# A change to a kernel

A Trainium2 kernel in raw Bass. Each change is traced through the code before it is run; then its result is given, and at the end why.

## The inputs

From the reference program:

~~~python
D_MODEL = 2048
BATCH = 1
SEQ = 256
DEPTH = 1
HEAD_DIM = 64
N_HEADS_SWA = 16
N_KV_SWA = 2
N_HEADS_FOX = 16
WINDOW = 128
BLOCK = 128
D_FF = 5632
CONV_WIDTH = 3
EPS = 1e-6
D_SWA = N_HEADS_SWA * HEAD_DIM
D_KV_SWA = N_KV_SWA * HEAD_DIM
D_FOX = N_HEADS_FOX * HEAD_DIM
D_MIX = D_SWA + D_FOX
D_IN = D_SWA + 2 * D_KV_SWA + 3 * D_FOX + N_HEADS_FOX
MIX_WIDTH = D_MODEL
HEAD_DIM_2 = 128
SB_HEADS = 8
SB_WIDTH = SB_HEADS * HEAD_DIM_2
SB_BLOCK = 128
GLA_HEADS = 4
GLA_HEAD_V = HEAD_DIM_2
GLA_HEAD_K = HEAD_DIM_2 // 2
GLA_WIDTH = GLA_HEADS * GLA_HEAD_V
GLA_KEY_WIDTH = GLA_HEADS * GLA_HEAD_K
GLA_GATE_RANK = 16
GLA_GATE_TAU = 16.0
GLA_CHUNK = 64
SGU_GROUPS = 4
SGU_WIDTH = MIX_WIDTH - SB_WIDTH - GLA_WIDTH
SGU_GROUP_DIM = SGU_WIDTH // SGU_GROUPS
SGU_CHUNK = 128
N_MIX_HEADS = MIX_WIDTH // HEAD_DIM_2
N_MEM = 256
XA_HEADS = 4
XA_HEAD_DIM = 128
XA_WIDTH = XA_HEADS * XA_HEAD_DIM
IN_WIDTH = sum(IN_SPLITS)
_drawn_inputs = setup_inputs
def setup_inputs(seed=0):
    out = dict(first_inputs(seed))
    for name, value in second_inputs(seed + 1).items():
        if name != "x":
            out[name + "_2"] = value
    return out
def setup_inputs(seed=0):
    import zlib
    import numpy as np
    out = dict(_drawn_inputs(seed))
    spreads = {}
    factors = {'conv_b': 3.208,
     'norm_mix_2': 5.144,
     'b_gla_gate_2': 7.893,
     'sgu_norm_2': 8.0,
     'b_sgu_2': 6.186,
     'out_norm_2': 8.0,
     'norm_xattn_2': 8.0,
     'norm_mem_2': 8.0,
     'final_norm_2': 2.76}
    for name, (base, spread) in spreads.items():
        noise = np.random.default_rng([zlib.crc32(name.encode()), seed]).standard_normal(out[name].shape)
        drawn = base * np.exp(spread * noise) if base else spread * noise
        out[name] = __import__('jax').numpy.asarray(drawn.astype(out[name].dtype))
    for name, factor in factors.items():
        out[name] = (out[name] * factor).astype(out[name].dtype)
    return out
~~~

## The kernel

This version passes the check below. Parts that the changes do not touch are left out, as marked.

~~~python
from contextlib import ExitStack
import concourse.bass as bass
from concourse import mybir
F32 = mybir.dt.float32
F32R = mybir.dt.float32r
BF16 = mybir.dt.bfloat16
I32 = mybir.dt.int32
ALU = mybir.AluOpType
ACT = mybir.ActivationFunctionType
AX = mybir.AxisListType.X
P = 128
S = 256
NB = S // P
D = 2048
KC = D // P
EPS = 1e-6
BIG = 1e30
HD = 64
NH = 16
D_SWA = NH * HD
# ... lines 21 to 34 left out
W = 512
PIECE = 1024
SLOTS = 4
KVF = 272
PLAN = (
# ... lines 40 to 45 left out
FIRST_PIECE = [sum(n for _, n in PLAN[:g]) for g in range(len(PLAN) + 1)]
GROUP = {}
for _g, (_name, _n) in enumerate(PLAN):
    GROUP.setdefault(_name, []).append(_g)
# ... lines 50 to 57 stand in the diff
PIECE_AT = [AT.get(g, 0) for g, (_, n) in enumerate(PLAN) for _ in range(n)]
for _name, _before in (("w_down", "w_up"),):
# ... lines 60 to 68 left out
READER = [GROUP[n][0] for n in ("q_a", "w_out_a", "w_up", "gla_qk", "xk", "w_out2", "xq")]
# ... lines 70 to 74 left out
def build(nc, A, out):
    with ExitStack() as ctx:
        def sem(name):
            return ctx.enter_context(nc.semaphore(name))
# ... lines 79 to 87 left out
        ident = keep("ident", [P, P])
# ... lines 89 to 98 left out
        stat = keep("stat", [P, 4 * 64])
        idle = ones[:, :].bitcast(BF16)
        part_sq = keep("part_sq", [P, NB, 8])
        x_row = keep("x_row", [P, S])
        keep("spacer", [P, 16])
        hT_hi, hT_lo = region([("hT_hi", [P, KC, S], F32R), ("hT_lo", [P, KC, S], F32R)])
# ... lines 105 to 117 stand in the diff
        k_dup = work[:, :, 0:256].rearrange("p b (v d n) -> p b v d n", v=2, d=2)
        _, sT_hi, sT_lo = region([("sT_after", [P, NB, D], F32), ("sT_hi", [P, 8, S], F32R), ("sT_lo", [P, 8, S], F32R)])
        _, mix_gain = region([("mix_gain_after", [P, 11776], F32), ("mix_gain", [P, D], F32)])
# ... lines 121 to 123 left out
        with ExitStack() as scope:
            def loc(name, shape, dt=F32):
                return scope.enter_context(nc.sbuf_tensor(name, shape, dt))
            mix2 = loc("mix2", [P, NB, D])
            with ExitStack() as inner:
                def part(name, shape, dt=F32):
                    return inner.enter_context(nc.sbuf_tensor(name, shape, dt))
# ... lines 131 to 179 left out
            with ExitStack() as inner:
                def part(name, shape, dt=F32):
                    return inner.enter_context(nc.sbuf_tensor(name, shape, dt))
# ... lines 183 to 185 left out
        bank = [ctx.enter_context(nc.psum_tensor(f"bank{i}", [P, 512], F32)) for i in range(4)]
        upper = ctx.enter_context(nc.psum_tensor("upper", [P, 4, 512], F32))
        bank += [upper[:, i, :] for i in range(4)]
        raw_loaded = [sem(f"raw_loaded{i}") for i in range(SLOTS)]
        hi_ready, lo_ready, mm_done = sem("hi_ready"), sem("lo_ready"), sem("mm_done")
        banks_free = sem("banks_free")
# ... lines 192 to 196 left out
        fr_loaded, fr_split_hi, fr_split_lo, fr_done = sem("fr_loaded"), sem("fr_split_hi"), sem("fr_split_lo"), sem("fr_done")
        ident_ready, pool_ready, dve_ready = sem("ident_ready"), sem("pool_ready"), sem("dve_ready")
        rows_T, tables_ready, first_row = sem("rows_T"), sem("tables_ready"), sem("first_row")
        k_T, lf_ready, lf_cleared = [sem(n) for n in ("k_T", "lf_ready", "lf_cleared")]
        squares, mean_ready, root_ready, rstd_ready, scaled = (
# ... lines 202 to 208 stand in the diff
                             "probs_T", "probsT_copied", "pv_done", "out_done")]
        gain_loaded, y_scaled, x_added = sem("gain_loaded"), sem("y_scaled"), sem("x_added")
        sq_first, mul_first, sums_ready = sem("sq_first"), sem("mul_first"), sem("sums_ready")
        up_scaled = sem("up_scaled")
# ... lines 213 to 217 left out
        swa_mean, swa_root, swa_rstd = sem("swa_mean"), sem("swa_root"), sem("swa_rstd")
# ... lines 219 to 229 left out
        xs_done, xmax_done, xneg_done, xexp_done, xrecip_done, xnorm_done, xpT_done, xpT_copied, xo_done, xo_hi, xo_lo = [
            sem(n) for n in ("xs_done", "xmax_done", "xneg_done", "xexp_done", "xrecip_done", "xnorm_done", "xpT_done",
                             "xpT_copied", "xo_done", "xo_hi", "xo_lo")]
        x_factors = sem("x_factors")
        stored, x_gained, first_block = sem("stored"), sem("x_gained"), sem("first_block")
# ... lines 235 to 240 stand in the diff
            return (sT_hi[:, c, :], sT_lo[:, c, :]) if c < 8 else (hT_hi[:, c, :], hT_lo[:, c, :])
        def head_factor(b, c):
            return stat[:, 4 + 2 * b + c // 2:5 + 2 * b + c // 2]
        def wide(t, s, kcs, w, at=0):
            return t[:, s, at:at + kcs * w].rearrange("p (k n) -> p k n", k=kcs)
        def broadcast(ap, shape):
            return ap.unsqueeze(2).broadcast_to(shape)
# ... lines 248 to 253 left out
        def evacuated(g, off=0):
            return EVACUATIONS[g + 1] + off
# ... lines 256 to 270 left out
            def group(src, col, g, i=None, step=0, pieces=(2,) * 8, w=W):
                row = 0
                for j, kcs in enumerate(pieces):
                    load(src, row, kcs, col, w, FIRST_PIECE[g] + j, i, step)
                    row += kcs * P
# ... lines 276 to 353 left out
        def _(pool):
            pool.memset(ident[:, :], 0.0).then_inc(ident_ready, 1)
            pool.wait_ge(ident_ready, 1)
# ... lines 357 to 364 stand in the diff
            pool.iota(distm[:, 128:384], [[-1, 256]], base=128, channel_multiplier=1, allow_small_or_imprecise_dtypes=True).then_inc(pool_ready, 1)
            pool.wait_ge(x_loaded[3], 16)
# ... lines 367 to 373 left out
            pool.affine_select(out=eye_f[:, :], in_=eye_f[:, :], compare_op=ALU.not_equal, fill=1.0, base=0,
                               pattern=[[-1, NH]], channel_multiplier=1).then_inc(pool_ready, 1)
            for t, fill in ((distm, BIG), (foxm, -BIG)):
                pool.affine_select(out=t[:, 0:128], in_=t[:, 0:128], compare_op=ALU.is_ge, fill=fill, base=0,
                                   pattern=[[-1, 128]], channel_multiplier=1).then_inc(pool_ready, 1)
                pool.affine_select(out=t[:, 128:384], in_=t[:, 128:384], compare_op=ALU.is_ge, fill=fill, base=128,
                                   pattern=[[-1, 256]], channel_multiplier=1).then_inc(pool_ready, 1)
            pool.wait_ge(pool_ready, 11)
            pool.affine_select(out=eye_f[:, :], in_=eye_f[:, :], compare_op=ALU.not_equal, fill=1.0, base=-32,
# ... lines 383 to 394 stand in the diff
            pool.wait_ge(mm_done, FIRST_PIECE[GROUP["gla_qk"][0]])
# ... lines 396 to 421 left out
        def _(act):
            def split(u, i=None, step=0, n=None):
                if u >= TOTAL:
                    return
                s = u % SLOTS
                n = n or piece_size(u)
                act.wait_ge(raw_loaded[s], 16 * (u // SLOTS + 1) + (0 if i is None else i * (16 * step // SLOTS)))
                if 0 <= u - FIRST_PIECE[GROUP["kv_a"][0]] < 4:
                    act.wait_ge(f_loaded[u - FIRST_PIECE[GROUP["kv_a"][0]]], 16)
                if u >= SLOTS:
                    act.wait_ge(mm_done, u - SLOTS + 1 + (0 if i is None else i * step))
                at = place(u, i, step)
                act.activation(w_hi[:, s, at:at + n], raw[:, s, 0:n], ACT.Copy).then_inc(hi_ready, 1)
# ... lines 435 to 447 left out
            def out_of(g, b):
                return bank[2 * (g % 2) + b][:, :]
            def copy_out(dst, g, b=0, func=ACT.Copy, scale=1.0):
                act.activation(dst, out_of(g, b), func, scale=scale).then_inc(banks_free, 1)
            def warm(k, func):
                act.wait_ge(dve_ready, 1)
                act.activation(stat[:, 240 + k:241 + k], ones[:, 0:1], func)
# ... lines 455 to 510 left out
            split(8)
# ... lines 512 to 560 stand in the diff
                o, factor = out_of(1, 0), st(0)[:, 0:1]
                for d in range(2):
                    act.activation(k_dup[:, 0, :, d, :], o[:, 0:P].rearrange("p (v n) -> p v n", v=2), ACT.Copy, scale=factor)
                act.activation(va[:, 0, :], o[:, P:2 * P], ACT.Copy, scale=factor)
                act.activation(fz[:, 0, :], o[:, 256:KVF], ACT.Copy, scale=factor).then_inc(banks_free, 1)
            def first_values(g):
                e = GROUP["v_b"].index(g)
                act.wait_ge(banks_free, evacuated(g - 1))
                copy_out(vb[:, 0, W * e:W * (e + 1)], g, scale=st(0)[:, 0:1])
# ... lines 570 to 580 left out
            def out_phase(chunks):
                at = GAIN_AT["grp"]
                for c in chunks:
                    if c % 2 == 0:
                        act.wait_ge(tr_done, (KC + c) // 2 + 1)
                    ins = act.activation(out_t(c)[0], bank[pair_bank(1, c // 2)][:, c % 2 * S:(c % 2 + 1) * S], ACT.Copy,
                                         scale=gains[:, at + c:at + c + 1])
# ... lines 588 to 611 stand in the diff
            split(early + 8)
            out_phase(range(8, KC))
# ... lines 614 to 881 left out
        def _(dve):
            def split(u, i=None, step=0, n=None):
                if u >= TOTAL:
                    return
                s = u % SLOTS
                n = n or piece_size(u)
                dve.wait_ge(hi_ready, u + 1 + (0 if i is None else i * step))
                at = place(u, i, step)
                dve.tensor_tensor(w_lo[:, s, at:at + n], raw[:, s, 0:n], w_hi[:, s, at:at + n].bitcast(F32),
                                  ALU.subtract).then_inc(lo_ready, 1)
# ... lines 892 to 905 left out
            def out_of(g, b):
                return bank[2 * (g % 2) + b][:, :]
# ... lines 908 to 948 left out
            def rows_out(dst, g, b):
                dve.tensor_tensor(dst, out_of(g, b).rearrange("p (a n) -> p a n", n=S),
                                  x_row[:, :].unsqueeze(1).broadcast_to([P, 2, S]), ALU.mult).then_inc(banks_free, 1)
# ... lines 952 to 965 left out
            dve.wait_ge(squares, 4)
            total_squares(0, 2)
            dve.tensor_scalar(st(0), st(0), 1.0 / D, EPS, ALU.mult, ALU.add).then_inc(mean_ready, 1)
            split(9)
# ... lines 970 to 1032 stand in the diff
                    dve.wait_ge(row_spread, 1)
                    dve.tensor_copy(x_row[:, :], bank[7][:, 0:S]).then_inc(row_ready, 1)
# ... lines 1035 to 1037 left out
            def keys_values():
# ... lines 1039 to 1044 left out
                dve.wait_ge(banks_free, evacuated(1))
                dve.tensor_tensor(fz[:, :, :], fz[:, :, :], bf[:, :].unsqueeze(1).broadcast_to([P, NB, 16]), ALU.add).then_inc(f_z, 1)
            def second_queries(j):
                if j == 1:
# ... lines 1049 to 1063 stand in the diff
                    dve.tensor_copy(conv[:, :, :].rearrange("p a b -> p (a b)"), bank[4][:, 0:4 * 2 * FFT]).then_inc(conv_ready, 1)
                    dve.tensor_copy(gains[:, KC:GAIN_ROWS], bank[4][:, 4 * 2 * FFT + KC:4 * 2 * FFT + GAIN_ROWS]).then_inc(tables_ready, 1)
                if j == 6:
                    dve.wait_ge(f_cum, 1)
# ... lines 1068 to 1088 stand in the diff
            def out_phase(chunks):
                at = GAIN_AT["grp"]
                for c in chunks:
                    if c % 2 == 0:
                        dve.wait_ge(hiT_done, (KC + c) // 2 + 1)
                    dve.scalar_tensor_tensor(out=out_t(c)[1], in0=bank[pair_bank(1, c // 2)][:, c % 2 * S:(c % 2 + 1) * S],
# ... lines 1095 to 1102 stand in the diff
                if name == "v_b":
                    token_out(vb[:, 1, W * e:W * (e + 1)], g, 0)
# ... lines 1105 to 1128 stand in the diff
            dve.wait_ge(sums_ready, n_sums[0])
            dve.tensor_scalar(half_stat(1), half_stat(1), 1.0 / D_SWA, EPS, ALU.mult, ALU.add).then_inc(mean_ready, 1)
            dve.wait_ge(root_ready, 2)
            dve.reciprocal(half_stat(1), half_stat(1)).then_inc(rstd_ready, 1)
# ... lines 1133 to 1596 left out
        def _(pe):
            def three(o, l_hi, l_lo, r_hi, r_lo, start, stop):
                pe.matmul(o, l_hi, r_hi, start=start, stop=False, skip_group_check=True)
                pe.matmul(o, l_hi, r_lo, start=False, stop=False, skip_group_check=True)
                return pe.matmul(o, l_lo, r_hi, start=False, stop=stop, skip_group_check=True)
            def group(g, mode, i=None, step=0, kcs=(2,) * 8, a_hi=hT_hi, a_lo=hT_lo, first=None, ahead=4, chunks=False, side=None):
                u = FIRST_PIECE[g]
                pair = 2 * (g % 2)
                if g >= 2:
                    pe.wait_ge(banks_free, evacuated(g - 2) + (0 if i is None else i * (4 if step else 0)))
                k = 0
                total = sum(kcs)
                for j, n in enumerate(kcs):
                    s = (u + j) % SLOTS
                    pe.wait_ge(lo_ready, u + j + 1 + (0 if i is None else i * step))
                    at = place(u + j, i, step)
                    hi, lo = wide(w_hi, s, n, W, at), wide(w_lo, s, n, W, at)
# ... lines 1614 to 1695 left out
            def table_rows():
# ... lines 1697 to 1699 left out
                for c in range(4):
                    pe.transpose(bank[4][:, c * 2 * FFT:(c + 1) * 2 * FFT], conv_rows[:, c, :], ident[0:2 * FFT, 0:2 * FFT])
# ... lines 1702 to 1708 stand in the diff
                pe.matmul(bank[6][:, 16:32], tri[:, :], lf2[:, 1, 0:16], start=False, stop=True)
# ... lines 1710 to 1770 stand in the diff
                def both(j):
# ... lines 1772 to 1776 left out
            def second_queries(j):
                if j == 1:
                    key_rows()
                if j == 3:
# ... lines 1781 to 1787 stand in the diff
            group(0, "T", first=0, ahead=2, side=lambda j: first_chunks(j // 2 + 1) if j in (0, 2, 4) else None)
            keys_values()
            group(2, "T", side=second_queries)
            def out_phase(quads):
                for q in quads:
                    if q == 0:
                        pe.wait_ge(banks_free, evacuated(READER[1] - 2))
                    if q == 2:
                        pe.wait_ge(loT_done, KC + 4)
                    if q in (0, 2, 4):
                        pe.wait_ge(scaled, 2 * (q // 2) + 2)
# ... lines 1799 to 1805 left out
            def out_piece(g, j, k0):
                u, pair = FIRST_PIECE[g] + j, 2 * (g % 2)
                pe.wait_ge(lo_ready, u + 1)
                hi, lo = wide(w_hi, u % SLOTS, 2, W), wide(w_lo, u % SLOTS, 2, W)
                for c in range(2):
                    k = k0 + 2 * j + c
                    pe.wait_ge(loT_done, KC + max(k + 1, 4))
                    a_hi, a_lo = out_t(k)
                    for b in range(NB):
                        ins = three(bank[pair + b][:, :], a_hi[:, b * P:(b + 1) * P], a_lo[:, b * P:(b + 1) * P],
# ... lines 1816 to 1837 stand in the diff
                for j in range(4):
                    out_piece(g, j, 8)
            for g in GROUP["w_out"]:
                pe.wait_ge(banks_free, evacuated(g - 2))
# ... lines 1842 to 2105 left out
~~~

## The check

Each version is built for the chip and then run in the instruction-level simulator with its race detector on. The run must end, and the outputs must be finite and agree with the reference within bounds. A version can fail by a data race, a semaphore race, a deadlock, NaN or inf, wrong values, a read of memory that it has not written, or a refusal by the build. The simulator fills memory that was never written with NaN and refuses most reads of bytes that still belong to an earlier tile.

## Change 1, to the kernel above

~~~diff
--- before.py
+++ after.py
@@ -50,8 +50,8 @@
 TOTAL = FIRST_PIECE[-1]
 EVACUATIONS = [sum(0 if name == "w_out_a" else 2 for name, _ in PLAN[:g]) for g in range(len(PLAN) + 1)]
 DOWN = [2] * 20 + [1] * 4
-EARLY = {25: 1, 27: 1, 29: 1, 31: 1, 32: 1, 33: 1, 34: 1}
-SPLITS = ({24: 3, 26: 4, 28: 5, 30: 6, 32: 7}, {25: 3, 27: 4, 29: 5, 31: 6, 33: 7})
+PAIRS = NH
+LATE = range(12, PAIRS)
 ROOM = 64
 STATIONARY = ("q_a", "q_b", "k_b", "w_up", "gla_qk", "sb_q", "sb_k", "xk", "xq")
 AT = {g: 16 for name in STATIONARY for g in GROUP[name]}
@@ -105,13 +105,13 @@
         (y_all,) = region([("y_all", [P, 4, D], F32)])
         ffn_gain, y_tok = y_all[:, 0, :], (y_all[:, 3, :], y_all[:, 1, :])
         hold = ctx.enter_context(nc.sbuf_tensor("h_place", [P, 2 * KC * S], F32))
-        (work, _, qaT, _, ka2, va, qbT, kbT, vb, eye2, eye_f, distm, foxm, probs, probsT, biased, sink, sink8,
+        (work, _, qaT, _, ka2, va, qbT, kbT, vb, eye2, eye_f, distm, foxm, probs, probsT, biased, sink, sink_neg,
          bf, fz, fm, fa, lf2, c8, cT2, gain_rows, conv_rows, junk, junk_d) = region([
-             ("work", [P, NB, D], F32), ("sT_place", [P, D], F32), ("qaT", [P, 8, S], F32), ("ka_spacer", [P, S], F32),
-             ("ka2", [P, 2, 2, S], F32), ("va", [P, NB, P], F32), ("qbT", [P, 8, S], F32), ("kbT", [P, 8, 2, S], F32),
+             ("work", [P, NB, D], F32), ("sT_place", [P, D], F32), ("qaT", [P, 8, S], F32), ("ka_spacer", [P, 3 * S], F32),
+             ("ka2", [P, 2, S], F32), ("va", [P, NB, P], F32), ("qbT", [P, 8, S], F32), ("kbT", [P, 8, S], F32),
              ("vb", [P, NB, 1024], F32), ("eye2", [P, NH], F32R), ("eye_f", [P, NH], F32), ("distm", [P, 384], F32), ("foxm", [P, 384], F32),
-             ("probs", [P, 3, 384], F32), ("probsT", [P, 2, 384], F32), ("biased", [P, 2, 384], F32),
-             ("sink", [P, NH], F32), ("sink8", [P, NH], F32), ("bf", [P, 16], F32), ("fz", [P, NB, 16], F32),
+             ("probs", [P, 2, 2, 384], F32), ("probsT", [P, 2, 2, 384], F32), ("biased", [P, 2, 2, 384], F32),
+             ("sink", [P, NH], F32), ("sink_neg", [P, NH], F32), ("bf", [P, 16], F32), ("fz", [P, NB, 16], F32),
              ("fm", [P, NB, 16], F32), ("fa", [P, NB, 16], F32), ("lf2", [P, NB, P], F32), ("c8", [P, NB, 16], F32),
              ("cT2", [P, S], F32R), ("gain_rows", [GAIN_ROWS, P], F32), ("conv_rows", [2 * FFT, 4, P], F32),
              ("junk", [P, 2048], BF16), ("junk_d", [P, 2048], BF16)])
@@ -202,7 +202,7 @@
             sem("squares"), sem("mean_ready"), sem("root_ready"), sem("rstd_ready"), sem("scaled"))
         scaled_act = sem("scaled_act")
         tr_done, hiT_done, loT_done = sem("tr_done"), sem("hiT_done"), sem("loT_done")
-        k_copied, k_cleared = sem("k_copied"), sem("k_cleared")
+        k_copied = sem("k_copied")
         f_z, f_abs, f_exp, f_ln, f_min, f_log, f_cum, f_c = [sem("f_" + n) for n in ("z", "abs", "exp", "ln", "min", "log", "cum", "c")]
         scores_done, biased_done, row_max, neg_max, exp_done, den_done, recip_done, probs_T, probsT_copied, pv_done, out_done = [
             sem(n) for n in ("scores_done", "biased_done", "row_max", "neg_max", "exp_done", "den_done", "recip_done",
@@ -235,6 +235,10 @@
         out_act, out_dve = sem("out_act"), sem("out_dve")
         def st(k, n=2):
             return stat[:, 4 * k:4 * k + n]
+        def st_pair(k):
+            return stat[:, 4 * k:4 * k + 4]
+        def by_head(ap):
+            return ap.rearrange("p (t b) -> p t b", b=NB)
         def half_stat(half):
             return stat[:, 4:8].rearrange("p (b k) -> p b k", k=2)[:, :, half]
         def out_t(c):
@@ -357,8 +361,6 @@
             pool.affine_select(out=ident[:, :], in_=ident[:, :], compare_op=ALU.not_equal, fill=1.0, base=0,
                                pattern=[[-1, P]], channel_multiplier=1).then_inc(ident_ready, 1)
             pool.memset(tri[:, :], 1.0).then_inc(pool_ready, 1)
-            pool.memset(ka2[:, :, :, :], 0.0).then_inc(k_cleared, 1)
-            pool.memset(kbT[:, :, :, :], 0.0).then_inc(k_cleared, 1)
             pool.memset(foxm[:, :], 0.0).then_inc(pool_ready, 1)
             pool.memset(eye_f[:, :], 0.0).then_inc(pool_ready, 1)
             pool.iota(distm[:, 0:128], [[-1, 128]], base=0, channel_multiplier=1, allow_small_or_imprecise_dtypes=True).then_inc(pool_ready, 1)
@@ -383,12 +385,16 @@
                                pattern=[[-1, NH]], channel_multiplier=1).then_inc(pool_ready, 1)
             pool.affine_select(out=distm[:, 128:384], in_=distm[:, 128:384], compare_op=ALU.is_ge, fill=BIG,
                                base=WINDOW - 1 - 128, pattern=[[1, 256]], channel_multiplier=-1).then_inc(pool_ready, 1)
+            for n, first in ((13, 64), (14, 96)):
+                pool.wait_ge(pool_ready, n)
+                pool.affine_select(out=eye_f[:, :], in_=eye_f[:, :], compare_op=ALU.not_equal, fill=1.0, base=-first,
+                                   pattern=[[-1, NH]], channel_multiplier=1).then_inc(pool_ready, 1)
             pool.wait_ge(swa_rstd, 1)
             for c in range(2):
                 for b in range(NB):
                     part = work[:, b, c * W:(c + 1) * W]
                     pool.tensor_tensor(part, part, head_factor(b, c).broadcast_to([P, W]), ALU.mult).then_inc(scaled, 1)
-            pool.wait_ge(scores_done, 2 * NH)
+            pool.wait_ge(scores_done, PAIRS)
             pool.dma_start(mix_gain[:, :], A["post_mix_g"][0].partition_broadcast(P)).then_inc(gain_loaded, 16)
             pool.wait_ge(mm_done, FIRST_PIECE[GROUP["w_down"][0]])
             pool.dma_start(ffn_gain[:, :], A["post_ffn_g"][0].partition_broadcast(P)).then_inc(gain_loaded, 16)
@@ -512,49 +518,38 @@
             split(9)
             root(1, 0, mean_ready, root_ready)
             split(10)
-            def probs_copy(i):
-                act.wait_ge(probs_T, i + 1)
-                if i >= 2:
-                    act.wait_ge(pv_done, i - 1)
-                act.activation(probsT[:, i % 2, :], bank[6][:, 0:384], ACT.Copy).then_inc(probsT_copied, 1)
-            def exps(i):
-                act.wait_ge(neg_max, i + 1)
-                if i >= 3:
-                    act.wait_ge(probs_T, i - 2)
-                    act.wait_ge(recip_done, i - 2)
-                s, r = i % 2, i % 3
-                nm, den, es = st(40 + r), st(43 + r), st(46 + r)
-                if i < NH:
-                    act.activation(es, nm, ACT.Exp, bias=sink[:, i:i + 1]).then_inc(exp_done, 1)
-                else:
-                    act.activation(es, nm, ACT.Exp).then_inc(exp_done, 1)
-                act.activation(probs[:, r, 0:128], biased[:, s, 0:128], ACT.Exp, bias=nm[:, 0:1], scale=HD ** -0.5,
-                               accum_out=den[:, 0:1]).then_inc(exp_done, 1)
-                act.activation(probs[:, r, 128:384], biased[:, s, 128:384], ACT.Exp, bias=nm[:, 1:2], scale=HD ** -0.5,
-                               accum_out=den[:, 1:2]).then_inc(exp_done, 1)
+            def probs_copy(p):
+                act.wait_ge(probs_T, p + 1)
+                if p >= 2:
+                    act.wait_ge(pv_done, p - 1)
+                act.activation(probsT[:, p % 2, :, :], upper[:, 2:4, 0:384], ACT.Copy).then_inc(probsT_copied, 1)
+            def exps(p):
+                act.wait_ge(neg_max, p + 1)
+                if p >= 2:
+                    act.wait_ge(probs_T, p - 1)
+                if p >= 3:
+                    act.wait_ge(recip_done, p - 2)
+                s, r = p % 2, p % 3
+                nm, den, es = st_pair(40 + r), st_pair(43 + r), st_pair(46 + r)
+                if p < NH // 2:
+                    for t in range(2):
+                        act.activation(es[:, 2 * t:2 * t + 2], nm[:, 2 * t:2 * t + 2], ACT.Exp, bias=sink[:, 2 * p + t:2 * p + t + 1])
+                for t in range(2):
+                    for b, (lo, hi) in enumerate(((0, 128), (128, 384))):
+                        c = 2 * t + b
+                        ins = act.activation(probs[:, s, t, lo:hi], biased[:, s, t, lo:hi], ACT.Exp, bias=nm[:, c:c + 1],
+                                             scale=HD ** -0.5, accum_out=den[:, c:c + 1])
+                ins.then_inc(exp_done, 1)
             def out_squares(heads, b, col):
-                act.wait_ge(out_done, heads.stop)
+                act.wait_ge(out_done, heads.stop // 2)
                 square(work[:, b, HD * heads.start:HD * heads.stop], col, squares, junk[:, 0:HD * len(heads)])
-            def head(i):
-                if i == 20:
-                    act.wait_ge(swa_mean, 1)
-                    act.activation(half_stat(0), half_stat(0), ACT.Sqrt).then_inc(swa_root, 1)
-                if 2 <= i < 2 * NH + 2:
-                    probs_copy(i - 2)
-                if i < 2 * NH:
-                    exps(i)
-                if i == 19:
+            def pair(p):
+                if p >= 1:
+                    probs_copy(p - 1)
+                exps(p)
+                if p == 9:
                     for b in range(NB):
                         out_squares(range(0, NH), b, stat[:, 4 + 2 * b:5 + 2 * b])
-                if i in (27, 28):
-                    out_squares(range(NH, 24), i - 27, part_sq[:, i - 27, 0:1])
-                if i == 2 * NH + 1:
-                    for b in range(NB):
-                        out_squares(range(24, 28), b, part_sq[:, b, 1:2])
-                    warm(2, ACT.Sqrt)
-                if i == 2 * NH + 2:
-                    for b in range(NB):
-                        out_squares(range(28, 2 * NH), b, part_sq[:, b, 2:3])
             def keys_values():
                 act.wait_ge(rstd_ready, 1)
                 act.wait_ge(banks_free, evacuated(0))
@@ -588,24 +583,36 @@
                     if c % 2:
                         ins.then_inc(hiT_done, 1)
             def last_sides(j, n):
-                if j % 2 and j > 0:
-                    head(4 * n + j // 2)
+                if j in (3, 7):
+                    pair(2 * n + j // 4)
+                if n == 5 and j == 0:
+                    act.wait_ge(swa_mean, 1)
+                    act.activation(half_stat(0), half_stat(0), ACT.Sqrt).then_inc(swa_root, 1)
             for n, g in enumerate(range(3, 8)):
                 group(g, side=lambda j, n=n: last_sides(j, n), take=(lambda g=g: first_values(g)) if g in GROUP["v_b"] else None)
             early = FIRST_PIECE[GROUP["w_out_a"][0]]
             for j in range(8):
                 split(early - 8 + j + SLOTS - 1)
-                last_sides(j - 1, 5)
+                if j:
+                    last_sides(j - 1, 5)
                 if j in (5, 7):
                     out_phase(range(2 * j - 10, 2 * j - 6))
-            head(23)
-            for i in range(24, 2 * NH + 3):
-                head(i)
-                if i == 24:
-                    act.wait_ge(mm_done, early)
-                    first_values(GROUP["v_b"][1])
-                if i in SPLITS[0]:
-                    split(early + SPLITS[0][i])
+            last_sides(7, 5)
+            split(early + 3)
+            act.wait_ge(mm_done, early)
+            first_values(GROUP["v_b"][1])
+            for p in LATE:
+                exps(p)
+                probs_copy(p - 1)
+                split(early + p - 8)
+                if p >= 14:
+                    out_squares(range(NH, 24), p - 14, part_sq[:, p - 14, 0:1])
+            probs_copy(PAIRS - 1)
+            for b in range(NB):
+                out_squares(range(24, 28), b, part_sq[:, b, 1:2])
+            warm(2, ACT.Sqrt)
+            for b in range(NB):
+                out_squares(range(28, 2 * NH), b, part_sq[:, b, 2:3])
             act.wait_ge(mean_ready, 2)
             act.activation(half_stat(1), half_stat(1), ACT.Sqrt).then_inc(root_ready, 1)
             scale_part(work, work, 2, head_factor)
@@ -970,63 +977,63 @@
             dve.wait_ge(root_ready, 1)
             dve.reciprocal(st(0), st(0)).then_inc(rstd_ready, 1)
             split(10)
-            def bias(i):
-                s = i % 2
-                dve.wait_ge(scores_done, i + 1)
-                if i >= 2:
-                    dve.wait_ge(exp_done, 3 * (i - 1))
-                h = i % NH
-                if i < NH:
-                    slope = 2.0 ** (-8.0 * (h + 1) / NH)
-                    dve.scalar_tensor_tensor(out=biased[:, s, :], in0=distm[:, :], scalar=-slope * HD ** 0.5,
-                                             in1=bank[4 + s][:, 0:384], op0=ALU.mult, op1=ALU.add).then_inc(biased_done, 2)
-                else:
-                    for b, (lo, hi) in enumerate(((0, 128), (128, 384))):
-                        dve.scalar_tensor_tensor(out=biased[:, s, lo:hi], in0=bank[4 + s][:, lo:hi], scalar=c8[:, b, h:h + 1],
-                                                 in1=foxm[:, lo:hi], op0=ALU.add, op1=ALU.add).then_inc(biased_done, 1)
-                dve.wait_ge(biased_done, 2 * (i + 1))
-                mx, nm = st(52 + i % 3), st(40 + i % 3)
-                dve.tensor_reduce(mx[:, 0:1], biased[:, s, 0:128], AX, ALU.max).then_inc(row_max, 1)
-                dve.tensor_reduce(mx[:, 1:2], biased[:, s, 128:384], AX, ALU.max).then_inc(row_max, 1)
-                dve.wait_ge(row_max, 2 * (i + 1))
-                if i < NH:
-                    dve.tensor_scalar(nm, mx, sink8[:, h:h + 1], -HD ** -0.5, ALU.max, ALU.mult).then_inc(neg_max, 1)
+            def bias(p):
+                s, r = p % 2, p % 3
+                dve.wait_ge(scores_done, p + 1)
+                if p >= 2:
+                    dve.wait_ge(exp_done, p - 1)
+                for t in range(2):
+                    h = (2 * p + t) % NH
+                    if p < NH // 2:
+                        slope = 2.0 ** (-8.0 * (h + 1) / NH)
+                        ins = dve.scalar_tensor_tensor(out=biased[:, s, t, :], in0=distm[:, :], scalar=-slope * HD ** 0.5,
+                                                       in1=bank[4 + t][:, 0:384], op0=ALU.mult, op1=ALU.add)
+                    else:
+                        for b, (lo, hi) in enumerate(((0, 128), (128, 384))):
+                            ins = dve.scalar_tensor_tensor(out=biased[:, s, t, lo:hi], in0=bank[4 + t][:, lo:hi],
+                                                           scalar=c8[:, b, h:h + 1], in1=foxm[:, lo:hi], op0=ALU.add, op1=ALU.add)
+                ins.then_inc(biased_done, 1)
+                dve.wait_ge(biased_done, p + 1)
+                mx, nm = st_pair(52 + r), st_pair(40 + r)
+                for b, (lo, hi) in enumerate(((0, 128), (128, 384))):
+                    dve.tensor_reduce(by_head(mx)[:, :, b], biased[:, s, :, lo:hi], AX, ALU.max).then_inc(row_max, 1)
+                dve.wait_ge(row_max, 2 * (p + 1))
+                if p < NH // 2:
+                    dve.scalar_tensor_tensor(out=by_head(nm), in0=by_head(mx), scalar=-HD ** -0.5,
+                                             in1=broadcast(sink_neg[:, 2 * p:2 * p + 2], [P, 2, NB]), op0=ALU.mult, op1=ALU.min
+                                             ).then_inc(neg_max, 1)
                 else:
                     dve.tensor_scalar(nm, mx, -HD ** -0.5, None, ALU.mult).then_inc(neg_max, 1)
-            def recip(i):
-                r = i % 3
-                den, es, rd = st(43 + r), st(46 + r), st(49 + r)
-                dve.wait_ge(exp_done, 3 * (i + 1))
-                if i >= 3:
-                    dve.wait_ge(out_done, i - 2)
-                if i < NH:
+            def recip(p):
+                r = p % 3
+                den, es, rd = st_pair(43 + r), st_pair(46 + r), st_pair(49 + r)
+                dve.wait_ge(exp_done, p + 1)
+                if p >= 3:
+                    dve.wait_ge(out_done, p - 2)
+                if p < NH // 2:
                     dve.tensor_tensor(rd, den, es, ALU.add).then_inc(den_done, 1)
-                    dve.wait_ge(den_done, i + 1)
+                    dve.wait_ge(den_done, p + 1)
                     dve.reciprocal(rd, rd).then_inc(recip_done, 1)
                 else:
                     dve.reciprocal(rd, den).then_inc(recip_done, 1)
-            def normalise(i):
-                dve.wait_ge(pv_done, i + 1)
-                dve.wait_ge(recip_done, i + 1)
-                dve.tensor_tensor(work[:, :, i * HD:(i + 1) * HD], bank[7][:, 0:P].rearrange("p (b n) -> p b n", b=NB),
-                                  broadcast(st(49 + i % 3), [P, NB, HD]), ALU.mult).then_inc(out_done, 1)
-            def head(i):
-                if i == 20:
-                    dve.wait_ge(squares, 6)
-                    dve.tensor_scalar(half_stat(0), half_stat(0), 1.0 / D_SWA, EPS, ALU.mult, ALU.add).then_inc(swa_mean, 1)
-                if i < 2 * NH:
-                    bias(i)
-                if i == 20:
-                    dve.wait_ge(swa_root, 1)
-                    dve.reciprocal(half_stat(0), half_stat(0)).then_inc(swa_rstd, 1)
-                if 1 <= i <= 2 * NH:
-                    recip(i - 1)
-                if 3 <= i < 2 * NH + 3:
-                    normalise(i - 3)
+            def normalise(p):
+                dve.wait_ge(pv_done, p + 1)
+                dve.wait_ge(recip_done, p + 1)
+                for b in range(NB):
+                    ins = dve.tensor_tensor(work[:, b, 2 * p * HD:2 * (p + 1) * HD].rearrange("p (t n) -> p t n", n=HD),
+                                            upper[:, 2:4, 384 + b * HD:384 + (b + 1) * HD],
+                                            broadcast(by_head(st_pair(49 + p % 3))[:, :, b], [P, 2, HD]), ALU.mult)
+                ins.then_inc(out_done, 1)
+            def pair(p):
+                bias(p)
+                if p >= 1:
+                    recip(p - 1)
+                if p >= 2:
+                    normalise(p - 2)
             dve.wait_ge(mm_done, FIRST_PIECE[1])
-            dve.wait_ge(pool_ready, 13)
+            dve.wait_ge(pool_ready, 15)
             dve.wait_ge(consts_loaded, 32)
-            dve.tensor_scalar(sink8[:, :], sink[:, :], HD ** 0.5, None, ALU.mult).then_inc(dve_ready, 1)
+            dve.tensor_scalar(sink_neg[:, :], sink[:, :], -1.0, None, ALU.mult).then_inc(dve_ready, 1)
             dve.tensor_copy(eye2[:, :], eye_f[:, :]).then_inc(dve_ready, 1)
             def first_rows(j):
                 if j == 1:
@@ -1049,15 +1056,12 @@
                     dve.wait_ge(f_z, 1)
                     dve.tensor_scalar(fm[:, :, :], fz[:, :, :], 0.0, None, ALU.min).then_inc(f_min, 1)
                     dve.wait_ge(k_T, 1)
-                    dve.wait_ge(k_cleared, 1)
-                    for half in range(2):
-                        rows = slice(half * HD, (half + 1) * HD)
-                        dve.tensor_copy(ka2[rows, :, half, :], bank[5][rows, :].rearrange("p (v n) -> p v n", v=2)).then_inc(k_copied, 1)
+                    dve.tensor_copy(ka2[:, :, :], bank[5][:, :].rearrange("p (v n) -> p v n", v=2)).then_inc(k_copied, 1)
                 if j == 3:
                     dve.wait_ge(f_ln, 1)
                     dve.wait_ge(f_min, 1)
                     dve.wait_ge(lf_cleared, 1)
-                    for d in range(2):
+                    for d in range(4):
                         dve.tensor_tensor(lf2[:, :, 32 * d:32 * d + 16], fm[:, :, :], fa[:, :, :], ALU.subtract).then_inc(lf_ready, 1)
                 if j == 4:
                     dve.wait_ge(conv_T, 1)
@@ -1068,21 +1072,16 @@
                     dve.tensor_scalar(c8[:, :, :].rearrange("p a b -> p (a b)"), bank[6][:, 0:32], HD ** 0.5, None, ALU.mult).then_inc(f_c, 1)
                     dve.tensor_scalar(cT2[:, :], bank[7][:, 0:S], -HD ** 0.5, None, ALU.mult).then_inc(f_c, 1)
                     dve.wait_ge(f_c, 2)
-                    dve.scalar_tensor_tensor(out=cT2[32:48, :], in0=bank[7][32:48, 0:S], scalar=-HD ** 0.5,
-                                             in1=cT2[32:48, :].bitcast(F32), op0=ALU.mult, op1=ALU.subtract).then_inc(f_c, 1)
+                    for rows in (slice(32, 48), slice(96, 112)):
+                        dve.scalar_tensor_tensor(out=cT2[rows, :], in0=bank[7][rows, 0:S], scalar=-HD ** 0.5,
+                                                 in1=cT2[rows, :].bitcast(F32), op0=ALU.mult, op1=ALU.subtract).then_inc(f_c, 1)
             group(1, side=first_rows, take=keys_values)
             group(2, side=second_queries)
             for b in range(NB):
                 rows_out(qaT[:, 4 + 2 * b:6 + 2 * b, :], 2, b)
-            def k_halves(g, pair):
-                dve.wait_ge(k_cleared, 2)
+            def k_rows(g, tile):
                 for b in range(NB):
-                    for half in range(2):
-                        rows = slice(half * HD, (half + 1) * HD)
-                        ins = dve.tensor_tensor(kbT[rows, pair + 2 * b:pair + 2 * b + 2, half, :],
-                                                out_of(g, b)[rows, :].rearrange("p (a n) -> p a n", n=S),
-                                                x_row[rows, :].unsqueeze(1).broadcast_to([HD, 2, S]), ALU.mult)
-                    ins.then_inc(banks_free, 1)
+                    rows_out(kbT[:, tile + 2 * b:tile + 2 * b + 2, :], g, b)
             def q_rows(g, tile):
                 for b in range(NB):
                     rows_out(qbT[:, tile + 2 * b:tile + 2 * b + 2, :], g, b)
@@ -1095,8 +1094,13 @@
                                              scalar=gains[:, at + c:at + c + 1], in1=out_t(c)[0].bitcast(F32),
                                              op0=ALU.mult, op1=ALU.subtract).then_inc(loT_done, 1)
             def last_sides(j, n):
-                if j % 2 and j > 0:
-                    head(4 * n + j // 2)
+                if j in (3, 7):
+                    pair(2 * n + j // 4)
+                if n == 5 and j == 0:
+                    dve.wait_ge(squares, 6)
+                    dve.tensor_scalar(half_stat(0), half_stat(0), 1.0 / D_SWA, EPS, ALU.mult, ALU.add).then_inc(swa_mean, 1)
+                    dve.wait_ge(swa_root, 1)
+                    dve.reciprocal(half_stat(0), half_stat(0)).then_inc(swa_rstd, 1)
             def projected(g):
                 name = PLAN[g][0]
                 e = GROUP[name].index(g)
@@ -1105,24 +1109,30 @@
                 elif name == "q_b":
                     q_rows(g, 4 * e)
                 else:
-                    k_halves(g, 4 * e)
+                    k_rows(g, 4 * e)
             for n, g in enumerate(range(3, 8)):
                 group(g, side=lambda j, n=n: last_sides(j, n), take=lambda g=g: projected(g))
             early = FIRST_PIECE[GROUP["w_out_a"][0]]
             for j in range(8):
-                last_sides(j - 1, 5)
+                if j:
+                    last_sides(j - 1, 5)
                 if j in (5, 7):
                     out_phase(range(2 * j - 10, 2 * j - 6))
                 split(early - 8 + j + SLOTS - 1)
-            head(23)
-            for i in range(24, 2 * NH + 3):
-                head(i)
-                if i == 24:
+            last_sides(7, 5)
+            for p in LATE:
+                bias(p)
+                if p == LATE.start:
                     dve.wait_ge(mm_done, early)
                     projected(GROUP["v_b"][1])
-                if i in SPLITS[1]:
-                    split(early + SPLITS[1][i])
-            dve.wait_ge(out_done, 2 * NH)
+                recip(p - 1)
+                split(early + p - 9)
+                normalise(p - 2)
+            recip(PAIRS - 1)
+            split(early + 7)
+            normalise(PAIRS - 2)
+            normalise(PAIRS - 1)
+            dve.wait_ge(out_done, PAIRS)
             dve.wait_ge(squares, 12)
             dve.tensor_reduce(half_stat(1), part_sq[:, :, 0:3], AX, ALU.add).then_inc(sums_ready, 1)
             n_sums[0] += 1
@@ -1702,7 +1712,7 @@
                 pe.transpose(bank[4][:, 4 * 2 * FFT:4 * 2 * FFT + GAIN_ROWS], gain_rows[:, :], ident[0:GAIN_ROWS, 0:GAIN_ROWS]
                              ).then_inc(conv_T, 1)
             def forget_sums():
-                pe.wait_ge(lf_ready, 2)
+                pe.wait_ge(lf_ready, 4)
                 pe.wait_ge(row_ready, 1)
                 pe.matmul(bank[6][:, 0:16], tri[:, :], lf2[:, 0, 0:16], start=True, stop=True)
                 pe.matmul(bank[6][:, 16:32], ones[:, :], lf2[:, 0, 0:16], start=True, stop=False)
@@ -1710,61 +1720,66 @@
                 pe.matmul(bank[7][:, 0:128], lf2[:, 0, :], tri[:, :], start=True, stop=True)
                 pe.matmul(bank[7][:, 128:256], lf2[:, 0, :], ones[:, :], start=True, stop=False)
                 pe.matmul(bank[7][:, 128:256], lf2[:, 1, :], tri[:, :], start=False, stop=True).then_inc(f_cum, 1)
-            def scores(i):
-                s, h = i % 2, i % NH
-                if i >= 2:
-                    pe.wait_ge(biased_done, 2 * (i - 1))
-                if i == 0:
-                    pe.wait_ge(k_copied, 2)
+            def scores(p):
+                if p >= 1:
+                    pe.wait_ge(biased_done, p)
+                if p == 0:
+                    pe.wait_ge(k_copied, 1)
                     pe.wait_ge(banks_free, evacuated(2))
                     pe.wait_ge(conv_ready, 1)
                     pe.wait_ge(tables_ready, 2)
-                if i == NH:
-                    pe.wait_ge(f_c, 3)
+                if p == NH // 2:
+                    pe.wait_ge(f_c, 4)
                     pe.wait_ge(banks_free, evacuated(5))
-                if i == NH + 8:
+                if p == 12:
                     pe.wait_ge(banks_free, evacuated(7))
-                o = bank[4 + s]
-                for b, (lo, hi) in enumerate(((0, 128), (128, 384))):
-                    n = hi - lo
-                    if i < NH:
-                        ins = pe.matmul(o[:, lo:hi], qaT[:, h // 2, b * P:(b + 1) * P], ka2[:, h // 8, h % 2, 0:n],
-                                        start=True, stop=True)
-                    else:
-                        pe.matmul(o[:, lo:hi], qbT[:, h // 2, b * P:(b + 1) * P], kbT[:, h // 2, h % 2, 0:n],
-                                  start=True, stop=False)
-                        ins = pe.matmul(o[:, lo:hi], eye2[:, h:h + 1].broadcast_to([P, P]), cT2[:, 0:n], start=False, stop=True)
+                swa = p < NH // 2
+                c = p % (NH // 2)
+                blocks = ((0, 128), (128, 384))
+                for b, (lo, hi) in enumerate(blocks):
+                    for t in range(2):
+                        rows = slice(t * HD, (t + 1) * HD)
+                        q = (qaT if swa else qbT)[rows, c, b * P:(b + 1) * P]
+                        k = ka2[rows, p // 4, 0:hi - lo] if swa else kbT[rows, c, 0:hi - lo]
+                        ins = pe.matmul(bank[4 + t][:, lo:hi], q, k, start=b == 0, stop=swa, skip_group_check=True)
+                if not swa:
+                    for b, (lo, hi) in enumerate(blocks):
+                        for t in range(2):
+                            rows, h = slice(t * HD, (t + 1) * HD), 2 * c + t
+                            ins = pe.matmul(bank[4 + t][:, lo:hi], eye2[rows, h:h + 1].broadcast_to([HD, P]), cT2[rows, 0:hi - lo],
+                                            start=False, stop=True, skip_group_check=True)
                 ins.then_inc(scores_done, 1)
-            def turn(i):
-                s = i % 3
-                pe.wait_ge(exp_done, 3 * (i + 1))
-                if i >= 1:
-                    pe.wait_ge(probsT_copied, i)
-                if i == 0:
-                    pe.wait_ge(f_c, 3)
-                for c in range(3):
-                    ins = pe.transpose(bank[6][:, c * P:(c + 1) * P], probs[:, s, c * P:(c + 1) * P], ident[:, :])
+            def turn(p):
+                pe.wait_ge(exp_done, p + 1)
+                if p >= 1:
+                    pe.wait_ge(probsT_copied, p)
+                if p == 0:
+                    pe.wait_ge(f_c, 4)
+                for t in range(2):
+                    for c in range(3):
+                        ins = pe.transpose(bank[6 + t][:, c * P:(c + 1) * P], probs[:, p % 2, t, c * P:(c + 1) * P], ident[:, :])
                 ins.then_inc(probs_T, 1)
-            def values(i):
-                s, h = i % 2, i % NH
-                pe.wait_ge(probsT_copied, i + 1)
-                if i >= 1:
-                    pe.wait_ge(out_done, i)
-                if i == NH + 8:
+            def values(p):
+                pe.wait_ge(probsT_copied, p + 1)
+                if p >= 1:
+                    pe.wait_ge(out_done, p)
+                if p == 12:
                     pe.wait_ge(banks_free, evacuated(8))
-                def v(b):
-                    return va[:, b, h // 8 * HD:(h // 8 + 1) * HD] if i < NH else vb[:, b, h * HD:(h + 1) * HD]
-                o = bank[7]
-                pe.matmul(o[:, 0:HD], probsT[:, s, 0:128], v(0), start=True, stop=True)
-                pe.matmul(o[:, HD:P], probsT[:, s, 128:256], v(0), start=True, stop=False)
-                pe.matmul(o[:, HD:P], probsT[:, s, 256:384], v(1), start=False, stop=True).then_inc(pv_done, 1)
-            def head(i):
-                if i < 2 * NH:
-                    scores(i)
-                if 2 <= i < 2 * NH + 2:
-                    turn(i - 2)
-                if 3 <= i < 2 * NH + 3:
-                    values(i - 3)
+                for t in range(2):
+                    h = (2 * p + t) % NH
+                    def v(b, h=h):
+                        return va[:, b, h // 8 * HD:(h // 8 + 1) * HD] if p < NH // 2 else vb[:, b, h * HD:(h + 1) * HD]
+                    o, turned = bank[6 + t], probsT[:, p % 2, t, :]
+                    pe.matmul(o[:, 384:448], turned[:, 0:128], v(0), start=True, stop=True)
+                    pe.matmul(o[:, 448:512], turned[:, 128:256], v(0), start=True, stop=False)
+                    ins = pe.matmul(o[:, 448:512], turned[:, 256:384], v(1), start=False, stop=True)
+                ins.then_inc(pv_done, 1)
+            def pair(p):
+                scores(p)
+                if p >= 1:
+                    turn(p - 1)
+                if p >= 2:
+                    values(p - 2)
             def nudge(o=bank[4]):
                 pe.matmul(o[:, 0:64], hT_hi[:, 0, 0:P], hT_hi[:, 0, 0:64], start=True, stop=True)
             def nudge_at(piece, side=None):
@@ -1781,7 +1796,7 @@
                     table_rows()
                 if j == 5:
                     pe.wait_ge(dve_ready, 3)
-                    pe.wait_ge(pool_ready, 13)
+                    pe.wait_ge(pool_ready, 15)
                     forget_sums()
             first_chunks(0)
             stay_warm(7, 6)
@@ -1816,22 +1831,29 @@
                                     hi[:, c, :], lo[:, c, :], k == 0, k == KC - 1)
                 ins.then_inc(mm_done, 1)
             def last_sides(j, n):
-                if j % 2:
-                    head(4 * n + j // 2)
-                elif n == 5 and j >= 4:
+                if j in (3, 7):
+                    pair(2 * n + j // 4)
+                elif n == 5 and j in (4, 6):
                     out_phase(range(j - 4, j - 2))
             for n, g in enumerate(range(3, 9)):
                 group(g, "tok" if g in GROUP["v_b"] else "T", side=lambda j, n=n: last_sides(j, n))
-            early = 0
-            for i in range(24, 2 * NH + 3):
-                head(i)
-                for _ in range(EARLY.get(i, 0)):
-                    if early == 0:
-                        pe.wait_ge(loT_done, KC + 8)
-                    if early == 4:
-                        pe.wait_ge(banks_free, evacuated(READER[1] - 1))
-                    out_piece(GROUP["w_out_a"][early // 4], early % 4, 0)
-                    early += 1
+            def early_piece(n):
+                if n == 0:
+                    pe.wait_ge(loT_done, KC + 8)
+                if n == 4:
+                    pe.wait_ge(banks_free, evacuated(READER[1] - 1))
+                out_piece(GROUP["w_out_a"][n // 4], n % 4, 0)
+            for p in LATE:
+                scores(p)
+                early_piece(p - LATE.start)
+                turn(p - 1)
+                values(p - 2)
+            early_piece(4)
+            turn(PAIRS - 1)
+            values(PAIRS - 2)
+            values(PAIRS - 1)
+            early_piece(5)
+            early_piece(6)
             out_phase(range(4, 8))
             out_piece(GROUP["w_out_a"][1], 3, 0)
             for g in GROUP["w_out_b"]:
~~~

### Trace

1. The diff, hunk by hunk.
- Constants: `EARLY`/`SPLITS` become `PAIRS = NH`, `LATE = range(12, 16)`.
- Region: `ka_spacer` 256→768 floats, `ka2` 1024→512, `kbT` 4096→2048, `probs` 1152→1536, `probsT` and `biased` 768→1536 each, `sink8`→`sink_neg`.
- Semaphores and helpers: `k_cleared` goes; `st_pair` and `by_head` are new.
- Pool: two memsets go, two `affine_select`s on `eye_f` are added, and the gain DMA waits `scores_done >= 16`.
- ACT: `probs_copy`, `exps` and `pair` work on two heads; late schedule rewritten.
- DVE: `bias`, `recip`, `normalise`, `k_rows`, the `lf2` copies, the `cT2` low rows and the late splits.
- PE: scores in banks 4 and 5, transposes in columns 0:384 of banks 6 and 7, value products in columns 384:512 of the same banks; late pieces.

2. Layout. The offset of `ka2` plus its size still ends at 9472 floats, and `qbT` ends at 11776. `kbT` now ends at 13824, exactly the range of `mix_gain` (11776 + 2048). The total falls by 128 floats (+384+768+768−2048). The gain DMA waits for 16 score groups, and `scores(15)` is the last reader of `kbT`. This closes. Late overlays over shifted tensors stand in left-out lines.

3. Are all new rows written? `ka2[:, :, :]` is copied over 128 partitions from bank 5, whose `k_dup` source duplicates each head in both halves. `kbT` is filled by `rows_out` for all partitions. The removed zeros are not needed, since each matmul takes only 64 rows: `rows = slice(t * HD, ...)`.

4. Forget bias. `eye_f` gains diagonals at 64 and 96. The Pool waits 13 then 14 and ends at 15, which DVE and PE await. `lf2` is filled at columns 0, 32, 64, 96, so `lf_ready` reaches 4. `cT2` rows 32:48 and 96:112 become low parts; `f_c` is 2 + 2 = 4, awaited as 4. For t = 1, rows 64+h and 96+h give high plus low. This closes.

5. Score accumulation. In bank 4, b = 0 uses `start=True`, clearing the bits of the bank; b = 1 uses False on clear bits and overwrites. The eye matmuls then add. The row tiles t = 0 and t = 1 write different banks, as the Trainium skill's PSUM page requires of row tiles that nothing orders. Values are correct.

6. Softmax arithmetic. `nm = min(-mx/8, -sink)` equals the old `-max(mx, 8*sink)/8`. Index c = 2t + b agrees in `by_head`, `den` and `rd`. The stat slots are four wide at stride four: 160..171, 172..183, 184..195, 196..207, 208..219. There is no overlap.

7. Slots. `exps(p)` writes `probs` slot p%2 after `probs_T >= p-1`, which is turn p−2. `biased` is rewritten after `exp_done >= p-1`. `den` and `es` wait for `recip_done >= p-2`; `rd` waits for `out_done >= p-2`. At p = 3: probs_T 2, recip_done 1, out_done 1. All of these close.

8. Late schedule, for deadlock. ACT has split early+3 before `LATE`; at p = 12 it splits early+4, needing `mm_done` early+1, from `early_piece(0)`, issued after `scores(12)`. That piece needs `loT_done >= KC + 8`, given by the two `out_phase` calls before. DVE splits early+3 at p = 12, then +4, +5, +6, and +7 after `recip(15)`. PE pieces 1 to 3 follow in step, and pieces 4 to 6 follow the loop. `squares` goes 4, 6, 8, 10, 12, matching waits of 6 and 12. At n = 5, j = 0 the `swa_mean`/`swa_root` exchange meets on ACT and DVE at the same step. No cycle appears.

9. Banks 6 and 7: who touches them at once? PE in `pair(p)` runs `turn(p - 1)` then `values(p - 2)`. Take p = 2. `turn(1)` ends with `probs_T` = 2. ACT's `probs_copy(1)`, released by `act.wait_ge(probs_T, p + 1)`, reads `upper[:, 2:4, 0:384]`: banks 6 and 7, all partitions. `values(0)` waits `probsT_copied >= 1`, which is the copy of pair 0, not of pair 1. It then writes `bank[6 + t][:, 384:448]` and 448:512. Does anything order `probs_copy(1)` with `values(0)`? The copy's other wait, `pv_done >= p-1`, applies only for p >= 2 and at p = 2 asks for `values(0)`, an earlier product. Nothing orders them either way.

10. Does this matter when the columns are disjoint? The bytes never meet. The Trainium skill's PSUM page, however, names the bank × 32-partition quadrant as the unit: a TensorE write and a ScalarE read of one bank at once raise `PSUM_COLLISION` at disjoint columns too, and the hardware does not arbitrate. Both accesses here cover all four quadrants, and the pattern recurs in a middle trip, p = 8: `probs_copy(7)` against `values(6)`. It is released by the same event, so overlap is very likely.

11. A second pair on the same banks. `normalise(p - 3)` on DVE reads columns 384:512 of banks 6 and 7 after `pv_done`. `turn(p - 1)` writes columns 0:384, waiting only `exp_done >= p` and `probsT_copied >= p-1`. `exp_done` p follows `bias(p-1)`, which DVE issues before `normalise(p-3)` in the same `pair(p-1)`. The `out_done` wait stands in `values`, after the turn. At p = 3, `turn(2)` and `normalise(0)` are unordered. ACT's `probs_copy(p-1)` and DVE's `normalise(p-2)` can also read one bank at once.

12. Did the earlier text have this? It kept transposes in `bank[6]` with ACT as reader and products in `bank[7]` with DVE as reader, each guarded by `probsT_copied` or `out_done`. The merge of both into two shared banks is what removes the guard. The bits cleared by `start=True` in `values` leave the transposed data in place, so values themselves are not lost by that.

13. Removed waits: `k_cleared` went with its memsets, and `k_copied` falls from 2 to 1 with one copy. The printed text shows no stray reader; left-out lines cannot be settled.

14. Weighing. Arithmetic, slots, counts and space close at byte level. What stays open is bank level: first `values(0)` against `probs_copy(1)`, on practically every schedule, then `turn(2)` against `normalise(0)`. If the detector judges PSUM by bank, as the check's account of a race suggests, it reports a PSUM bank conflict; if it judges by bytes only, the version passes. The forecast is a data race.

Verdict before the run: it fails with a data race (chance of passing: 42 in 100).

### Result

The version failed with a data race.

~~~text
PsumBankConflict: PSUM bank conflict (core 0): Activation READ(upper) and the earlier PE WRITE(upper) both use PSUM bank 6, partitions 0-31, and nothing orders them: the earlier instruction is PE instruction #781 and engine Activation is only synchronized with PE instructions through #778.
Prior Instruction I-6257 :  PE Matmult out=[dt.float32@upper_set+1472:[[2048, 128], [1, 64]]] in=[dt.float32@va_set+128:[[256, 128], [1, 64]], dt.float32@probsT_set+256:[[1536, 128], [1, 128]]] start_tensor_calc=False stop_tensor_calc=True tile_size=(128, 128) tile_position=(0, 0) 
Current Instruction I-1479 : ACT Activation wait:S[probs_T]>=2 out=[dt.float32@probsT_set+768:[[1536, 128], [1, 768]]] in=[dt.float32@upper_set+1024:[[2048, 128], [512, 2], [1, 384]], 0, 1, 0] func=ActivationFunctionType.Copy  update:S[probsT_copied]++1
~~~

## Trying a fix

Step 9 found this fault: PE #781 is a product of `values(0)`, ACT reads in `probs_copy(1)`, and `probs_T` ≥ 2 reaches only #778, in `turn(1)`. Step 11 names the sibling pairs, `turn` and `probs_copy` against `normalise`; the same banks need all three ordered.

~~~diff
--- before.py
+++ after.py
@@ -521,6 +521,6 @@
             def probs_copy(p):
                 act.wait_ge(probs_T, p + 1)
-                if p >= 2:
-                    act.wait_ge(pv_done, p - 1)
+                if p >= 1:
+                    act.wait_ge(pv_done, p)
                 act.activation(probsT[:, p % 2, :, :], upper[:, 2:4, 0:384], ACT.Copy).then_inc(probsT_copied, 1)
             def exps(p):
@@ -1019,4 +1019,5 @@
             def normalise(p):
                 dve.wait_ge(pv_done, p + 1)
+                dve.wait_ge(probsT_copied, min(p + 2, PAIRS))
                 dve.wait_ge(recip_done, p + 1)
                 for b in range(NB):
@@ -1754,4 +1755,6 @@
                 if p >= 1:
                     pe.wait_ge(probsT_copied, p)
+                if p >= 2:
+                    pe.wait_ge(out_done, p - 1)
                 if p == 0:
                     pe.wait_ge(f_c, 4)
~~~

Banks 6 and 7 now pass in one order: `turn(p)`, `values(p - 1)`, `probs_copy(p)`, `normalise(p - 1)`, then `turn(p + 1)` and `values(p)`, whose waits cover the earlier readers. Each new wait looks back to work already issued by its peer, and `min` covers the last pair, so no cycle appears. No space changes. The risk is a hidden fault in the late overlays or left-out lines. Chance of passing: 74 in 100.

The patched version passed the check.

The run confirms that the three edits together remove the reported conflict; none was tested alone, and no chip ran the patched version. It cures the fault: the order is real, and each wait closes one unordered pair. It gives up overlap among ACT's copy, PE's work and DVE's `normalise`. "Already issued by its peer" is false: the waits on `pv_done` and `probsT_copied` name work of the same trip, yet form no cycle.

## Why change 1 failed

The deciding rule is the check's own: one PSUM bank and the same partitions with nothing ordering the two engines, whatever the columns. The PSUM page of the Trainium skill agrees, per bank × quadrant. A chip is harmed when the two overlap in time: colliding reads mostly return wrong data. Before the change transposes and products had a bank each, guarded by `probsT_copied` and `out_done`.

The trace in hindsight. The forecast was right, and step 9 decided it. The remark of step 14, "as the check's account of a race suggests", has no support: that account says nothing of banks. The result settles the doubt of the same step, "if it judges by bytes only, the version passes": the check judges by bank.

The "very likely" overlap of step 10 was not run on a chip, and its ground, "released by the same event", is not exact: `probs_copy(7)` waits for `probs_T`, while `values(6)` follows `turn(7)` in PE's queue and waits for `probsT_copied` and `out_done`. Step 11's second pair, `turn(2)` with `normalise(0)`, is unordered in the printed code but was not reported; the patched version orders it through `out_done`. Step 11's two readers, `probs_copy(p-1)` and `normalise(p-2)`, it orders through `probsT_copied`. Steps 2 and 13 left unseen lines open and rested no finding on them.

To carry over. When a change puts two results that different engines evacuate into disjoint columns of one PSUM bank in the same 32-partition quadrant, check that semaphores order every TensorE write there with every other engine's access to that bank and quadrant, not just to the same columns, and that they order the two readers with each other.
